# A change to a kernel

A Trainium2 kernel in Tile. Each change is traced through the code before it is run; then its result is given, and at the end why.

## The inputs

From the reference program:

~~~python
D_MODEL = 1024
BATCH = 1
SEQ = 512
DEPTH = 1
HEAD_DIM = 64
NA_HEADS = 8
NB_HEADS = 8
NB_KV_HEADS = 2
GRID_W = 64
NA_KH_MAX = 8
NA_KW = 16
WIN = 128
BLOCK = 128
ROPE_THETA = 10000.0
D_FF = 2816
EPS = 1e-6
WIDTH_A = NA_HEADS * HEAD_DIM
WIDTH_BQ = NB_HEADS * HEAD_DIM
WIDTH_BKV = NB_KV_HEADS * HEAD_DIM
D_IN = 3 * WIDTH_A + WIDTH_BQ + 2 * WIDTH_BKV + 2 * D_MODEL
SPLITS = (WIDTH_A, 2 * WIDTH_A, 3 * WIDTH_A,
          3 * WIDTH_A + WIDTH_BQ,
          3 * WIDTH_A + WIDTH_BQ + WIDTH_BKV,
          3 * WIDTH_A + WIDTH_BQ + 2 * WIDTH_BKV,
          3 * WIDTH_A + WIDTH_BQ + 2 * WIDTH_BKV + D_MODEL)
DEPTH_2 = 2
N_MIXERS = 2
CONV_K = 4
M_INNER = 2 * D_MODEL
M_HEADS = 4
M_DV = M_INNER // M_HEADS
M_DK = M_DV // 2
M_CHUNK = 64
R_WIDTH = 3 * D_MODEL // 2
R_BLOCKS = 8
R_BS = R_WIDTH // R_BLOCKS
LRU_C = 8.0
N_A = (DEPTH_2 + 1) // 2
N_B = DEPTH_2 // 2
_drawn_inputs = setup_inputs
def setup_inputs(seed=0):
    out = dict(first_inputs(seed))
    for name, value in second_inputs(seed + 1).items():
        if name != "x":
            out[name + "_2"] = value
    return out
def setup_inputs(seed=0):
    import zlib
    import numpy as np
    out = dict(_drawn_inputs(seed))
    spreads = {}
    factors = {'ffn1_norm': 3.975,
     'mix_norm': 8.0,
     'na_rpb': 5.038,
     'sink_logit': 8.0,
     'ffn2_norm': 4.755,
     'm_conv_b_2': 3.162,
     'm_b_i_2': 64.0,
     'm_skip_2': 3.59,
     'r_b_a_2': 55.734,
     'r_b_x_2': 29.102,
     'm_norm_w_2': 3.101}
    for name, (base, spread) in spreads.items():
        noise = np.random.default_rng([zlib.crc32(name.encode()), seed]).standard_normal(out[name].shape)
        drawn = base * np.exp(spread * noise) if base else spread * noise
        out[name] = __import__('jax').numpy.asarray(drawn.astype(out[name].dtype))
    for name, factor in factors.items():
        out[name] = (out[name] * factor).astype(out[name].dtype)
    return out
~~~

## The kernel

This version passes the check below. Parts that the changes do not touch are left out, as marked.

~~~python
from contextlib import ExitStack
import concourse.bass as bass
import concourse.tile as tile
from concourse import mybir
from concourse.masks import make_identity
from concourse._compat import with_exitstack
F32 = mybir.dt.float32
F32R = mybir.dt.float32r
AF = mybir.ActivationFunctionType
ALU = mybir.AluOpType
PSUM = bass.MemoryType.PSUM
P = 128
T = 512
D = 1024
KD = D // P
FF = 2816
KF = FF // P
EPS = 1e-6
NEG = -1e30
BIG = 3e38
WU = 1024
BOOST = 75
EVAC = 100
VEC = {}
_n = 0
for _name, _w in (
    ("g1", 8), ("gm", 8), ("g2", 8), ("gf", 8), ("l0", 8), ("l1", 8), ("fin", 8),
    ("mcw", 64), ("mcb", 16), ("mnw", 16), ("msk", 16),
    ("rcw", 48), ("rcb", 12), ("rba", 12), ("rbx", 12), ("lam", 12),
    ("sink", 8), ("bi", 1), ("bf", 1),
):
    VEC[_name] = (_n, _w)
    _n += _w
NVEC = _n
PAD = 414
@with_exitstack
def kernel_body(ctx: ExitStack, tc: tile.TileContext, a, out):
    nc = tc.nc
    V, S, G, PE = nc.vector, nc.scalar, nc.gpsimd, nc.tensor
    cp = ctx.enter_context(tc.tile_pool(name="cp", bufs=1))
    op = ctx.enter_context(tc.tile_pool(name="op", bufs=1))
    ap = ctx.enter_context(tc.tile_pool(name="ap", bufs=62))
    wp = ctx.enter_context(tc.tile_pool(name="wp", bufs=5))
    sp = ctx.enter_context(tc.tile_pool(name="sp", bufs=32))
    hp = ctx.enter_context(tc.tile_pool(name="hp", bufs=KD))
    rp = ctx.enter_context(tc.tile_pool(name="rp", bufs=2))
    vp = ctx.enter_context(tc.tile_pool(name="vp", bufs=5))
    dp = ctx.enter_context(tc.tile_pool(name="dp", bufs=12, space=bass.MemoryType.DRAM))
    pp = ctx.enter_context(tc.tile_pool(name="pp", bufs=4, space=PSUM))
    qp = ctx.enter_context(tc.tile_pool(name="qp", bufs=4, space=PSUM))
    def act_tile(dt=F32):
        return ap.tile([P, T], dt, tag="act", name="act")
    def bank():
        return pp.tile([P, T], F32, tag="bank", name="bank")
    def ctile(dt=F32):
        return ap.tile([P, T], dt, tag="act", name="chain")
    def cbank():
        return qp.tile([P, T], F32, tag="cbank", name="cbank")
    def small(n):
        return sp.tile([P, 16], F32, tag="small", name="small")[:, :n]
    def f(t):
        return t.bitcast(F32)
    vec = cp.tile([P, NVEC + PAD], F32, tag="vec", name="vec")
    S.dma_start(vec[:, :NVEC], a["vec"])
    def vc(name, i=0, n=None):
        o, w = VEC[name]
        return vec[:, o + i : o + i + (1 if n is None else n)]
    ident = cp.tile([P, P], F32, tag="ident", name="ident")
    make_identity(nc, ident)
    ones = op.tile([P, T], F32, tag="ones", name="ones")
    V.memset(ones, 1.0)
    warm = cp.tile([P, 1], F32, tag="warm", name="warm")
    S.activation(warm, ones[:, :1], AF.Silu)
    mhalf = cp.tile([P, 16], F32, tag="mhalf", name="mhalf")
    G.memset(mhalf, -0.5)
    def wload(src, cols=WU, adding=False):
        with tc.high_priority(offset=BOOST * (2 if adding else 1)):
            raw = wp.tile([P, WU], F32, tag="raw", name="raw", bufs=4)
            nc.sync.dma_start(raw[:, :cols], src)
            hi = wp.tile([P, WU], F32R, tag="hi", name="hi")
            S.copy(hi[:, :cols], raw[:, :cols])
            lo = wp.tile([P, WU], F32R, tag="lo", name="lo")
            if adding:
                S.activation(lo[:, :cols], f(hi[:, :cols]), AF.Copy, scale=-1.0)
                G.dma_start(lo[:, :cols], src, accum_op=ALU.add)
                return hi, lo
            V.tensor_tensor(lo[:, :cols], raw[:, :cols], f(hi[:, :cols]), op=ALU.subtract)
        return hi, lo
    with tc.high_priority(offset=1000):
        first = [wload(a["gu1"][0])]
    h = []
    for k in range(KD):
        t = hp.tile([P, T], F32, tag="h", name="h")
        with tc.high_priority(offset=1000):
            nc.sync.dma_start(t, a["xT"][k * P : (k + 1) * P, :])
        h.append(t)
    def mm3(ps, st, mv, start, stop):
        PE.matmul(ps, st[0], mv[0], start=start, stop=False)
        PE.matmul(ps, st[0], mv[1], start=False, stop=False)
        PE.matmul(ps, st[1], mv[0], start=False, stop=stop)
    def cut(pair, sl):
        return pair[0][:, sl], pair[1][:, sl]
    def split(x, mk=act_tile):
        hi = mk(F32R)
        S.copy(hi, x)
        lo = mk(F32R)
        V.tensor_tensor(lo, x, f(hi), op=ALU.subtract)
        return hi, lo
    def rowcol(t):
        return t.rearrange("p (r c) -> p r c", c=64)
    def colrow(t):
        return t.rearrange("p (c r) -> p r c", r=8)
    def operand(x, gain, perm=False):
        xs = []
        for k in range(KD):
            hi, lo = act_tile(F32R), act_tile(F32R)
            xi, hv, lv = (rowcol(x[k]), colrow(hi), colrow(lo)) if perm else (x[k], hi, lo)
            with tc.high_priority(offset=200):
                S.activation(hv, xi, AF.Copy, scale=gain[:, k : k + 1])
                V.scalar_tensor_tensor(lv, xi, gain[:, k : k + 1], f(hv), op0=ALU.mult, op1=ALU.subtract)
            xs.append((hi, lo))
        return xs
    def group(w, xs, ps=None, start=True, stop=True, base=0):
        if ps is None:
            ps = bank()
        n = len(xs)
        for k in range(n):
            c = (base + k) * P
            mm3(ps, cut(w, slice(c, c + P)), xs[k], start and k == 0, stop and k == n - 1)
        return ps
# ... lines 131 to 145 left out
        ps = cbank()
# ... lines 147 to 152 left out
    def rstd(ms):
        rs = small(4)
        V.tensor_scalar(rs, ms, 1.0 / D, EPS, op0=ALU.mult, op1=ALU.add)
        G.tensor_tensor(rs, rs, mhalf[:, :4], op=ALU.pow)
        return rs
    def rows(rs):
        ps = cbank()
        for b in range(4):
            PE.transpose(ps[:, b * P : (b + 1) * P], rs[:, b : b + 1].to_broadcast([P, P]), ident)
        rb = rp.tile([P, T], F32, tag="rb", name="rb")
        V.tensor_copy(rb, ps)
        return rb
    def opening(make, x, perm=False):
        gs = [make(0), make(1)]
        rs = rstd(sumsq(x, perm))
        gs.append(make(2))
        rb = rows(rs)
        gs.append(make(3))
        return gs, rs, rb
    def silu2(ps, rb):
        g = act_tile()
        with tc.high_priority(offset=EVAC):
            V.tensor_tensor(g, ps, rb, op=ALU.mult)
        S.activation(g, g, AF.Silu)
        return g
    def raw_load(parts, adds):
        raw = wp.tile([P, WU], F32, tag="raw", name="raw", bufs=4)
        c = 0
        for src in parts:
            n = src.shape[-1]
            nc.sync.dma_start(raw[:, c : c + n], src)
            c += n
        if adds is not None:
            G.dma_start(raw.rearrange("p (r c) -> p r c", r=2), adds.unsqueeze(1).to_broadcast([P, 2, T]),
                        accum_op=ALU.add)
        return raw
    def wsplit(raw):
        hi = wp.tile([P, WU], F32R, tag="hi", name="hi")
        S.copy(hi, raw)
        lo = wp.tile([P, WU], F32R, tag="lo", name="lo")
        V.tensor_tensor(lo, raw, f(hi), op=ALU.subtract)
        return hi, lo
    class Pair:
        def __init__(self, top, low, wide=False):
            self.top, self.low, self.w, self.wide = top, low, {}, wide
        def load(self):
            top, low = self.top, self.low
            with tc.high_priority(offset=BOOST):
                self.r2 = raw_load([low[:, T:], top[:, :T]], low[:, :T])
                self.r1 = raw_load([top], None)
        def halves(self, raw, one, two):
            hl = wsplit(raw)
            self.w[one], self.w[two] = cut(hl, slice(0, T)), cut(hl, slice(T, WU))
        def first(self):
            with tc.high_priority(offset=BOOST):
                self.halves(self.r1, "a11", "a12")
                self.halves(self.r2, "s1", "s3")
        def sums(self):
            r1, r2 = self.r1, self.r2
            with tc.high_priority(offset=BOOST):
                V.tensor_tensor(r2[:, :T], r2[:, :T], r1[:, :T], op=ALU.add)
                V.tensor_tensor(r2[:, T:], r2[:, :T], r1[:, T:], op=ALU.add)
                self.halves(r2, "s2", "s4")
        def last(self):
            with tc.high_priority(offset=BOOST):
                if self.wide:
                    t = wp.tile([P, WU], F32, tag="raw", name="raw", bufs=4)
                    hi, lo = (wp.tile([P, WU], F32R, tag=n, name=n) for n in ("hi", "lo"))
                else:
                    t, hi, lo = (vp.tile([P, T + 32], dt, tag="v", name="v") for dt in (F32, F32R, F32R))
                nc.sync.dma_start(t[:, :T], self.low[:, T:])
                S.copy(hi[:, :T], t[:, :T])
                V.tensor_tensor(lo[:, :T], t[:, :T], f(hi[:, :T]), op=ALU.subtract)
            self.w["a22"] = cut((hi, lo), slice(0, T))
    HT = T // 2
    L, R = slice(0, HT), slice(HT, T)
    def xhalves(x, gain, rb):
        b = {n: [] for n in ("b11", "b21", "b22", "t1", "t2", "t3", "t4")}
        def step(k):
            xn = []
            for i in (k, k + 4):
                t = act_tile()
                V.scalar_tensor_tensor(t, x[i], gain[:, i : i + 1], rb, op0=ALU.mult, op1=ALU.mult)
                xn.append(t)
            one, two = xn
            b1 = act_tile(F32R)
            S.copy(b1[:, L], one[:, L])
            V.tensor_tensor(b1[:, R], one[:, L], f(b1[:, L]), op=ALU.subtract)
            b["b11"].append((b1[:, L], b1[:, R]))
            b2 = split(two)
            b["b21"].append(cut(b2, L))
            b["b22"].append(cut(b2, R))
            t12, t34 = ctile(), ctile()
            V.tensor_tensor(t12[:, L], one[:, L], one[:, R], op=ALU.subtract)
            V.scalar_tensor_tensor(t12[:, R], t12[:, L], -1.0, two[:, R], op0=ALU.mult, op1=ALU.subtract)
            V.tensor_tensor(t34[:, L], two[:, R], one[:, R], op=ALU.subtract)
            V.scalar_tensor_tensor(t34[:, R], t12[:, R], -1.0, two[:, L], op0=ALU.mult, op1=ALU.subtract)
            for t, n in ((t12, ("t1", "t2")), (t34, ("t3", "t4"))):
                pr = split(t, ctile)
                b[n[0]].append(cut(pr, L))
                b[n[1]].append(cut(pr, R))
        return b, step
    def product(ps, w, xk):
        for k in range(4):
            mm3(ps, cut(w, slice(k * P, k * P + P)), xk[k], k == 0, k == 3)
    def quarters(t):
        return t.rearrange("p (r c) -> p r c", c=HT)
    def twice(t):
        return t.unsqueeze(1).to_broadcast([P, 2, HT])
    def pair_products(pair, b, nxt, between):
        w = pair.w
        if nxt:
            nxt.load()
        m = bank()
        product(m[:, L], w["a11"], b["b11"])
        p1 = ctile()
        with tc.high_priority(offset=EVAC):
            S.copy(p1[:, L], m[:, L])
        c1, c2 = cbank(), cbank()
        product(c1[:, L], w["a12"], b["b21"])
        if nxt:
            nxt.first()
        between(0)
        product(c2[:, L], w["s1"], b["t1"])
        product(c2[:, R], w["s3"], b["t3"])
        product(c1[:, R], w["s2"], b["t2"])
        one, two, v = act_tile(), act_tile(), act_tile()
        with tc.high_priority(offset=EVAC):
            V.tensor_tensor(quarters(one), quarters(c1), twice(p1[:, L]), op=ALU.add)
            V.tensor_tensor(quarters(v), quarters(c2), twice(one[:, R]), op=ALU.add)
            V.scalar_tensor_tensor(two[:, R], c2[:, R], 1.0, v[:, L], op0=ALU.mult, op1=ALU.add)
        between(1)
        c3 = bank()
        product(c3[:, L], w["s4"], b["b22"])
        if nxt:
            nxt.sums()
        product(c3[:, R], w["a22"], b["t4"])
        if nxt:
            nxt.last()
        with tc.high_priority(offset=EVAC):
            V.tensor_tensor(one[:, R], c3[:, L], v[:, L], op=ALU.add)
            V.tensor_tensor(two[:, L], c3[:, R], v[:, R], op=ALU.add)
        return one, two
    def hidden(pair, b, nxt, between):
        g, u = pair_products(pair, b, nxt, between)
        S.activation(g, g, AF.Silu)
        V.scalar_tensor_tensor(u, u, -1.0, g, op0=ALU.mult, op1=ALU.mult)
        return split(u)
    def ffn(x, gain, gu, dn, pre=None):
        xs = operand(x, gain)
        pre = pre or [wload(gu[0])]
        ws = pre
        pre, _, rb = opening(lambda n: group(ws[n] if n < len(ws) else wload(gu[n]), xs, (bank if n < 2 else cbank)()), x)
        def plain(j):
            pg, pu = pre[2 * j : 2 * j + 2] if j < 2 else [group(wload(gu[2 * j + i]), xs) for i in range(2)]
            s = silu2(pg, rb)
            u = act_tile()
            with tc.high_priority(offset=EVAC):
                V.tensor_tensor(u, pu, rb, op=ALU.mult)
            V.tensor_tensor(u, u, s, op=ALU.mult)
            return split(u)
        def down(o, w, base, us):
            ps = group(w, us, base=base)
            with tc.high_priority(offset=EVAC):
                V.scalar_tensor_tensor(x[o], ps, 0.5, x[o], op0=ALU.mult, op1=ALU.add)
        def down_two(o, k0):
            c = slice(k0 * P, k0 * P + T)
            with tc.high_priority(offset=BOOST):
                raw = raw_load([dn[o][:, c], dn[o + 1][:, c]], None)
                return wsplit(raw)
        b, step = xhalves(x, gain, rb)
        pr = [plain(0), plain(1)]
        for k in range(4):
            step(k)
        pr += [plain(2), plain(3)]
        def down_job(j):
            if j >= 20:
                return lambda i: None
            o, got, us = 2 * (j % 4), [], old
            def step(i):
                if i < 0:
                    got.append(down_two(o, 4 * (j // 4 - 1)))
                else:
                    down(o + i, got[0], 4 * i, us)
            return step
        cur = Pair(gu[8], gu[9])
# ... lines 339 to 355 left out
    def mixer(x):
        xs = operand(x, vc("gm", 0, 8), perm=True)
        win = a["win"]
        pre, rs, rb = opening(lambda n: group(wload(win[4 * (n % 2) + n // 2]), xs, (bank if n < 2 else cbank)()), x, True)
        def q_group(i):
            ps = pre[2 * i] if i < 2 else group(wload(win[i]), xs)
            t = act_tile()
            with tc.high_priority(offset=EVAC):
                V.scalar_tensor_tensor(t, ps, 0.125, rb, op0=ALU.mult, op1=ALU.mult)
            return t
        def k_group(i):
            ps = pre[2 * i + 1] if i < 2 else group(wload(win[4 + i]), xs)
            t = act_tile()
            with tc.high_priority(offset=EVAC):
                V.tensor_tensor(t, ps, rb, op=ALU.mult)
            return t
        def v_groups():
            vps = [bank() for _ in range(4)]
            for kk in range(4):
                w = wload(win[8 + kk])
                for b in range(4):
                    for j in range(2):
                        k = 2 * kk + j
                        mm3(vps[b], cut(xs[k], slice(b * P, b * P + P)), cut(w, slice(j * T, (j + 1) * T)),
                            k == 0, k == KD - 1)
            for b in range(4):
                t = vp.tile([P, T + 32], F32, tag="v", name="v")
                with tc.high_priority(offset=EVAC):
                    S.activation(t[:, :T], vps[b], AF.Copy, scale=rs[:, b : b + 1])
                va.append(t)
        rope_t = {}
        def rope_tables():
            for i in range(2):
                t = act_tile()
                S.dma_start(t, a["rope"][i])
                rope_t[i] = t
        def rope(ps, scale):
            t = act_tile()
            with tc.high_priority(offset=EVAC):
                V.scalar_tensor_tensor(rowcol(t), colrow(ps), scale, colrow(rb), op0=ALU.mult, op1=ALU.mult)
            r = act_tile()
            for q in range(4):
                s = q ^ 1
                nc.sync.dma_start(r[32 * q : 32 * q + 32, :], t[32 * s : 32 * s + 32, :])
            V.tensor_tensor(t, t, rope_t[0], op=ALU.mult)
            V.tensor_tensor(r, r, rope_t[1], op=ALU.mult)
            V.tensor_tensor(t, t, r, op=ALU.add)
            return t
        def kb_group():
            rope_tables()
            bk.append(rope(group(wload(win[16]), xs), 1.0))
        def qb_group(i):
            bq.append(rope(group(wload(win[12 + i]), xs), 0.125))
        def vb_group():
            ps = group(wload(win[17]), xs)
            t = act_tile()
            with tc.high_priority(offset=EVAC):
                V.tensor_tensor(rowcol(t), colrow(ps), colrow(rb), op=ALU.mult)
            pv = bank()
            for b in range(4):
                PE.transpose(pv[:, b * P : (b + 1) * P], t[:, b * P : (b + 1) * P], ident)
            vb = act_tile()
            S.copy(vb, pv)
            bv.append(vb)
        def gate(i):
            ps = group(wload(win[i]), xs)
            g = act_tile()
            with tc.high_priority(offset=EVAC):
                V.tensor_tensor(g, ps, rb, op=ALU.mult)
            S.activation(g, g, AF.Tanh, scale=0.5)
            return g
        def branch(br, o2, gts, y):
            w = wload(br[o2])
            for j in range(2):
                ps = group(w, y, base=4 * j)
                g = gts[2 * o2 + j]
                with tc.high_priority(offset=EVAC):
                    V.scalar_tensor_tensor(g, g, 1.0, ps, op0=ALU.add, op1=ALU.mult)
        def softmax(ps, n, e, bt, nm, sm, i, init):
            sx = ctile()
            V.tensor_tensor_reduce(sx[:, :n], ps, bt, scale=-1.0, scalar=init, op0=ALU.add, op1=ALU.min,
                                   accum_out=nm[:, i : i + 1])
            S.activation(e, sx[:, :n], AF.Exp, bias=nm[:, i : i + 1], scale=-1.0, accum_out=sm[:, i : i + 1])
        qc, kc, va, bk, bq, bv, ga, gb, ya, yb = ([] for _ in range(10))
        bias = {}
        def bias_tile(i):
            if i not in bias:
                bias[i] = ctile()
                S.dma_start(bias[i], a["bias"][i])
        def na_scores(i, hf):
# ... lines 446 to 502 left out
        def gqa_consts():
# ... lines 504 to 510 left out
            t = cp.tile([P, 8], F32, tag="nsink", name="nsink")
# ... lines 512 to 556 left out
        def gqa_out(nb, po):
            if not yb:
                yb.extend((act_tile(F32R), act_tile(F32R)) for _ in range(4))
            for i in range(4):
                hv, lv = (colrow(z)[:, 2 * nb : 2 * nb + 2, :] for z in yb[i])
                pi = rowcol(po)[:, 2 * i : 2 * i + 2, :]
                S.copy(hv, pi)
                V.tensor_tensor(lv, pi, f(hv), op=ALU.subtract)
        def add_gate(lst, i):
            lst.append(gate(i))
# ... lines 567 to 578 left out
        def fills(n=1):
            for _ in range(n):
                if fill:
                    fill.pop()()
        its = [(i, hf) for i in range(4) for hf in range(2)]
# ... lines 584 to 617 left out
    mixer(h)
    ffn(h, vc("g2", 0, 8), a["gu2"], a["dn2"])
    def mlstm(x):
        g0 = small(8)
        V.tensor_tensor(g0, vc("gf", 0, 8), vc("l0", 0, 8), op=ALU.mult)
        xs = operand(x, g0)
        with tc.high_priority(offset=BOOST):
            raw = wp.tile([P, WU], F32, tag="raw", name="raw", bufs=4)
            nc.sync.dma_start(raw, a["mif"])
            wf = wp.tile([P, WU], F32R, tag="hi", name="hi")
            S.copy(wf, raw)
            w2, r2 = (z.rearrange("p (k m) -> p k m", m=P)[:, :, 64:] for z in (wf, raw))
            V.tensor_tensor(w2, r2, f(w2), op=ALU.subtract)
        psf = cbank()
        for k in range(KD):
            for i in range(2):
                PE.matmul(psf, wf[:, k * P : (k + 1) * P], xs[k][i], start=k + i == 0, stop=k + i == KD)
        pre = [group(wload(a["mh"][0][0]), xs)]
        s1 = sumsq(x)
        s2 = sumsq(x, gain=vc("gf", 0, 8))
        pre += [group(wload(a["mh"][0][j]), xs) for j in (1, 2)]
        rs1 = rstd(s1)
        ms = small(4)
        V.tensor_tensor(ms, rs1, rs1, op=ALU.mult)
        V.tensor_tensor(ms, ms, s2, op=ALU.mult)
        rs = rstd(ms)
        V.tensor_tensor(rs, rs, rs1, op=ALU.mult)
        rsh = small(4)
        V.tensor_scalar(rsh, rs, 0.5, None, op0=ALU.mult)
        rb = rows(rs)
        neg = cp.tile([P, 64], F32, tag="neg", name="neg")
        V.tensor_scalar(neg, vc("mcw", 0, 64), -1.0, None, op0=ALU.mult)
        nwh = cp.tile([P, 16], F32, tag="nwh", name="nwh")
        V.tensor_copy(nwh, vc("mnw", 0, 16))
        skq = cp.tile([P, 16], F32, tag="skq", name="skq")
        V.tensor_copy(skq, vc("msk", 0, 16))
        R = slice(0, 4)
        gT, em, cT = (cp.tile([P, 16], F32, tag=n, name=n) for n in ("gT", "em", "cT"))
        def row():
            return ctile()[R, :]
        def row_sum(ps):
            t = ctile()
            S.copy(t[0:64, :], ps[64:128, :])
            V.tensor_tensor(t[0:64, :], ps[0:64, :], t[0:64, :], op=ALU.add)
            return t
        def gate_rows():
            it, ft = row(), row()
            pf = row_sum(psf)
            V.tensor_tensor(it, pf[0:4, :], rb[0:4, :], op=ALU.mult)
            V.tensor_scalar(it, it, vc("bi")[R], None, op0=ALU.add)
            V.tensor_tensor(ft, pf[32:36, :], rb[32:36, :], op=ALU.mult)
            V.tensor_scalar(ft, ft, vc("bf")[R], None, op0=ALU.add)
            ps = cbank()
            for b in range(4):
                PE.transpose(ps[:, 4 * b : 4 * b + 4], ft[:, b * P : (b + 1) * P], ident[R, R])
            fT, t = small(16), small(16)
            V.tensor_copy(fT, ps[:, :16])
            V.scalar_tensor_tensor(t, fT, -1.0, fT, op0=ALU.mult, op1=ALU.max)
            S.activation(t, t, AF.Exp, scale=-1.0)
            l = log1p(t, lambda: small(16))
            V.scalar_tensor_tensor(fT, fT, 0.0, l, op0=ALU.min, op1=ALU.subtract)
            ps = cbank()
            for b in range(4):
                PE.transpose(ps[R, b * P : (b + 1) * P], fT[:, 4 * b : 4 * b + 4], ident)
            ct, gt, cm = row(), row(), row()
            V.tensor_tensor_scan(ct, ones[R, :], ps[R, :], 0.0, op0=ALU.mult, op1=ALU.add)
            V.tensor_tensor(gt, it, ct, op=ALU.subtract)
            V.tensor_tensor_scan(cm, ones[R, :], gt, 0.0, op0=ALU.mult, op1=ALU.max)
            V.tensor_tensor(ct, ct, cm, op=ALU.add)
            ps = cbank()
            for i, t in enumerate((gt, ct, cm)):
                for b in range(4):
                    c = 16 * i + 4 * b
                    PE.transpose(ps[:, c : c + 4], t[:, b * P : (b + 1) * P], ident[R, R])
            V.tensor_copy(gT, ps[:, 0:16])
            S.activation(em, ps[:, 16:32], AF.Exp, scale=-1.0)
            V.tensor_copy(cT, ps[:, 32:48])
        def residual():
            rb1 = rows(rs1)
            for k in range(KD):
                V.scalar_tensor_tensor(x[k], x[k], vc("gf", k), rb1, op0=ALU.mult, op1=ALU.mult)
        st = [dict() for _ in range(4)]
        b, step = xhalves(x, g0, rb)
        def pair_of(n, hd, j):
            m = hd + 1 if n == "x" else hd
            c = j + (4 if n == "z" else 0)
            return Pair(a["mh"][m][c], a["mh"][m][c + 1], True)
        def pair_run(jobs):
            cur = pair_of(*jobs[0])
            cur.load()
            cur.first()
            cur.sums()
            cur.last()
            for i, (n, hd, j) in enumerate(jobs):
                if n is None:
                    hd()
                    continue
                more = [q for q in jobs[i + 1 :] if q[0]]
                nxt = pair_of(*more[0]) if more else None
                one, two = pair_products(cur, b, nxt, lambda i: None)
                cur = nxt
                if n == "z":
                    S.activation(one, one, AF.Silu)
                    S.activation(two, two, AF.Silu, scale=-1.0)
                    st[hd].setdefault("z2", []).extend((one, two))
                else:
                    s_ = st[hd + 1]
                    for t, sign in ((one, 1), (two, -1)):
                        hi, lo = act_tile(F32R), act_tile(F32R)
                        S.activation(hi, t, AF.Copy, scale=float(sign))
                        if sign > 0:
                            V.tensor_tensor(lo, t, f(hi), op=ALU.subtract)
                        else:
                            V.scalar_tensor_tensor(lo, t, -1.0, f(hi), op0=ALU.mult, op1=ALU.subtract)
                        s_.setdefault("xm", []).append((hi, lo))
                        s_.setdefault("xr", []).append((t, sign))
        def x_proj(hd):
            xm, xr = [], []
            for j in range(4):
                ps = pre.pop(0) if pre else group(wload(a["mh"][hd][j]), xs)
                t = act_tile()
                with tc.high_priority(offset=EVAC):
                    V.tensor_tensor(t, ps, rb, op=ALU.mult)
                xm.append(split(t))
                xr.append((t, 1))
            st[hd].update(xm=xm, xr=xr)
        def x_conv(hd):
            xc2, xcs = [], []
            for j, (t, sign) in enumerate(st[hd].pop("xr")):
                c = conv(t, "mcw", 16, "mcb", 4 * hd + j, neg if sign < 0 else None)
                S.activation(c, c, AF.Silu)
                xc2.append(c)
                xcs.append(split(c))
            st[hd].update(xc2=xc2, xcs=xcs)
        def v_proj(hd):
            xm = st[hd].pop("xm")
            vps = [bank() for _ in range(4)]
            for kk in range(2):
                w = wload(a["mh"][hd][14 + kk], adding=True)
                for b in range(4):
                    for j in range(2):
                        k = 2 * kk + j
                        mm3(vps[b], cut(xm[k], slice(b * P, b * P + P)), cut(w, slice(j * T, (j + 1) * T)),
                            k == 0, k == 3)
            vt = []
            for b in range(4):
                hi = vp.tile([P, T + 32], F32R, tag="v", name="v")
                lo = act_tile(F32R)
                with tc.high_priority(offset=EVAC):
                    S.copy(hi[:, :T], vps[b])
                    V.tensor_tensor(lo, vps[b], f(hi[:, :T]), op=ALU.subtract)
                G.memset(hi[:, T : T + 2].bitcast(F32), 1.0)
                vt.append((hi, lo))
            st[hd]["v"] = vt
        def qk_proj(hd):
            xcs = st[hd].pop("xcs")
            qk = []
            for i in range(2):
                w = wload(a["mh"][hd][12 + i], adding=True)
                w3 = tuple(z.rearrange("p (k m) -> p k m", k=4) for z in w)
                for m in range(2):
                    ps = bank()
                    for k in range(4):
                        mm3(ps, tuple(z[:, k, m * P : (m + 1) * P] for z in w3), xcs[k], k == 0, k == 3)
                    hi, lo = act_tile(F32R), act_tile(F32R)
                    scale = (1.0 / 16, 1.0)[i]
                    with tc.high_priority(offset=EVAC):
                        S.activation(hi, ps, AF.Copy, scale=scale)
                        V.scalar_tensor_tensor(lo, ps, scale, f(hi), op0=ALU.mult, op1=ALU.subtract)
                    qk.append((hi, lo))
            st[hd]["qk"] = qk
        def o_proj(hd):
            ops = [bank() for _ in range(4)]
            for kk in range(4):
                w = wload(a["mh"][hd][8 + kk])
                for b in range(4):
                    for j in range(2):
                        k = 2 * kk + j
                        mm3(ops[b], cut(xs[k], slice(b * P, b * P + P)), cut(w, slice(j * T, (j + 1) * T)),
                            k == 0, k == KD - 1)
            ot = []
            for b in range(4):
                t = ctile()
                with tc.high_priority(offset=EVAC):
                    S.activation(t, ops[b], AF.Tanh, scale=rsh[:, b : b + 1])
                if hd:
                    d = dp.tile([P, T], F32, tag="og", name="og")
                    nc.sync.dma_start(d, t)
                    t = d
                ot.append(t)
            st[hd]["o"] = ot
        def o_load(hd):
            for b_ in range(4):
                t = act_tile()
                nc.sync.dma_start(t, st[hd]["o"][b_])
                st[hd]["o"][b_] = t
        def scores(hd):
            qk = st[hd].pop("qk")
            ps = cbank()
            for b in range(4):
                c = 4 * b + hd
                PE.transpose(ps[:, b * P : (b + 1) * P], cT[:, c : c + 1].to_broadcast([P, P]), ident)
            cb = ctile()
            V.tensor_copy(cb, ps)
            sm = []
            for s in range(4):
                n = T - s * P
                ps = cbank()
                for k in range(2):
                    mm3(ps[:, :n], cut(qk[2 + k], slice(s * P, s * P + P)), cut(qk[k], slice(s * P, T)), k == 0, k == 1)
                e = ctile()
                V.tensor_scalar(e[:, :n], cb[:, s * P :], gT[:, 4 * s + hd : 4 * s + hd + 1], 0.0,
                                op0=ALU.subtract, op1=ALU.max)
                S.activation(e[:, :n], e[:, :n], AF.Exp, scale=-1.0)
                G.affine_select(e[:, :P], e[:, :P], pattern=[[1, P]], compare_op=ALU.is_ge, fill=0.0,
                                base=0, channel_multiplier=-1)
                V.tensor_tensor(e[:, :n], ps[:, :n], e[:, :n], op=ALU.mult)
                hi, lo = act_tile(F32R), act_tile(F32R)
                S.copy(hi[:, :n], e[:, :n])
                V.tensor_tensor(lo[:, :n], e[:, :n], f(hi[:, :n]), op=ALU.subtract)
                sm.append((hi, lo))
            st[hd]["sm"] = sm
        def numer(hd):
            sm, vt, qp = st[hd].pop("sm"), st[hd].pop("v"), st[hd]["o"]
            s1, s2, dn, ss = small(4), small(4), small(4), small(4)
            for b in range(4):
                pa, pb = cbank(), cbank()
                for s in range(b + 1):
                    wh, wl = cut(sm[s], slice((b - s) * P, (b - s) * P + P))
                    vh, vl = vt[s]
                    for ps, c0, c1, n in ((pa, 0, 256, 256), (pb, 256, 514, 258)):
                        PE.matmul(ps[:, :n], wh, vh[:, c0:c1], start=s == 0, stop=False)
                        PE.matmul(ps[:, :256], wh, vl[:, c0 : c0 + 256], start=False, stop=False)
                        PE.matmul(ps[:, :n], wl, vh[:, c0:c1], start=False, stop=s == b)
                V.tensor_copy(dn[:, b : b + 1], pb[:, 256:257])
                t = qp[b]
                V.scalar_tensor_tensor(t[:, :256], t[:, :256], 1.0, pa[:, :256], op0=ALU.add, op1=ALU.mult,
                                       accum_out=s1[:, b : b + 1])
                V.scalar_tensor_tensor(t[:, 256:], t[:, 256:], 1.0, pb[:, :256], op0=ALU.add, op1=ALU.mult,
                                       accum_out=s2[:, b : b + 1])
            V.tensor_tensor(s1, s1, s2, op=ALU.add)
            V.tensor_scalar(s1, s1, -1.0 / T, None, op0=ALU.mult)
            for b in range(4):
                t = ctile()
                S.activation(t, qp[b], AF.Square, bias=s1[:, b : b + 1], accum_out=ss[:, b : b + 1])
            w_ = small(4)
            V.scalar_tensor_tensor(dn, dn, -1.0, dn, op0=ALU.mult, op1=ALU.max)
            V.tensor_tensor(dn, dn, em.rearrange("p (b h) -> p h b", h=4)[:, hd, :], op=ALU.max)
            V.reciprocal(w_, dn)
            V.tensor_scalar(w_, w_, 0.5, None, op0=ALU.mult)
            V.tensor_tensor(ss, ss, w_, op=ALU.mult)
            V.tensor_tensor(ss, ss, w_, op=ALU.mult)
            V.tensor_scalar(ss, ss, 1.0 / T, EPS, op0=ALU.mult, op1=ALU.add)
            G.tensor_tensor(ss, ss, mhalf[:, :4], op=ALU.pow)
            V.tensor_tensor(w_, w_, ss, op=ALU.mult)
            for b in range(4):
                V.tensor_scalar(qp[b], qp[b], s1[:, b : b + 1], w_[:, b : b + 1], op0=ALU.add, op1=ALU.mult)
        def y_out(hd):
            qp, xc2, z2 = st[hd].pop("o"), st[hd].pop("xc2"), st[hd].pop("z2")
            ys = []
            for j in range(4):
                ps = cbank()
                for b in range(4):
                    PE.transpose(ps[:, b * P : (b + 1) * P], qp[b][:, j * P : (j + 1) * P], ident)
                i = 4 * hd + j
                S.activation(xc2[j], xc2[j], AF.Copy, scale=skq[:, i : i + 1])
                V.scalar_tensor_tensor(xc2[j], ps, nwh[:, i : i + 1], xc2[j], op0=ALU.mult, op1=ALU.add)
                V.tensor_tensor(xc2[j], xc2[j], z2[j], op=ALU.mult)
                ys.append(split(xc2[j], ctile))
            st[hd]["y"] = ys
        def out_proj(hd, o0=0, o1=4):
            ys = st[hd]["y"]
            for o2 in range(o0, o1):
                w = wload(a["mo"][hd][o2], adding=True)
                for j in range(2):
                    ps = group(w, ys, base=4 * j)
                    o = 2 * o2 + j
                    with tc.high_priority(offset=EVAC):
                        V.tensor_tensor(x[o], ps, x[o], op=ALU.add)
        x_proj(0)
        gate_rows()
        x_conv(0)
        for hd in range(4):
            o_proj(hd)
        for k in range(4):
            step(k)
        residual()
        v_proj(0)
        qk_proj(0)
        for hd in range(3):
            z = [("z", hd, 0), ("z", hd, 2)]
            xj = [("x", hd, 0), ("x", hd, 2)]
            scores(hd)
            if hd:
                o_load(hd)
            pair_run(z + [(None, lambda: numer(hd), 0)] + xj)
            y_out(hd)
            v_proj(hd + 1)
            x_conv(hd + 1)
            if hd < 2:
                out_proj(hd)
            else:
                pair_run([("z", 3, 0), ("z", 3, 2)])
            qk_proj(hd + 1)
        scores(3)
        o_load(3)
        out_proj(2, 0, 1)
        numer(3)
        out_proj(2, 1, 3)
        y_out(3)
        out_proj(2, 3, 4)
        out_proj(3)
    def log1p(y, mk):
        z = mk()
        V.tensor_scalar(z, y, 2.0, None, op0=ALU.add)
        V.reciprocal(z, z)
        V.tensor_tensor(z, z, y, op=ALU.mult)
        z2 = mk()
        V.tensor_tensor(z2, z, z, op=ALU.mult)
        p = mk()
        V.tensor_scalar(p, z2, 1.0 / 19, None, op0=ALU.mult)
        for d in range(17, 1, -2):
            V.scalar_tensor_tensor(p, p, 1.0 / d, z2, op0=ALU.add, op1=ALU.mult)
        V.scalar_tensor_tensor(p, p, 1.0, z, op0=ALU.add, op1=ALU.mult)
        V.tensor_scalar(p, p, 2.0, None, op0=ALU.mult)
        return p
    def conv(t, w, nt, b, i, taps=None):
        c = act_tile()
        taps = vc(w, 0, 4 * nt) if taps is None else taps
        def tap(j):
            return taps[:, j * nt + i : j * nt + i + 1]
        V.tensor_scalar(c, t, tap(3), vc(b, i), op0=ALU.mult, op1=ALU.add)
        for j in range(2, -1, -1):
            s = 3 - j
            V.scalar_tensor_tensor(c[:, s:], t[:, : T - s], tap(j), c[:, s:], op0=ALU.mult, op1=ALU.add)
        return c
    mlstm(h)
    def rglru(x):
        xs = operand(x, vc("l1", 0, 8))
        pre, _, rb = opening(lambda j: group(wload(a["rxr"][j]), xs, (bank if j < 2 else cbank)()), x)
# ... lines 958 to 963 left out
        S.activation(t, t, AF.Exp, scale=-1.0)
# ... lines 965 to 967 left out
        V.tensor_tensor(spl, spl, l, op=ALU.add)
        sp4, sp2 = small(12), small(12)
        V.tensor_scalar(sp4, spl, -4.0, None, op0=ALU.mult)
        V.tensor_scalar(sp2, spl, 2.0, None, op0=ALU.mult)
        blocks = ((0, 0), (1, 0), (0, 1), (1, 1), (2, 1), (1, 2), (2, 2))
        st = [dict() for _ in range(4)]
        def x_proj(p):
            xc, xcs = [], []
            for j in range(3):
                i = 3 * p + j
                ps = pre.pop(0) if pre else group(wload(a["rxr"][i]), xs)
                t = act_tile()
                with tc.high_priority(offset=EVAC):
                    V.tensor_tensor(t, ps, rb, op=ALU.mult)
                c = conv(t, "rcw", 12, "rcb", i)
                xc.append(c)
                xcs.append(split(c))
            st[p].update(xc=xc, xcs=xcs)
        def g_proj(p):
            st[p]["z2"] = [silu2(group(wload(a["rg"][3 * p + j]), xs), rb) for j in range(3)]
# ... lines 988 to 1004 left out
        def recur(p):
# ... lines 1006 to 1024 left out
            return ys
        def out_proj(hf, ys, o0=0, o1=KD):
            for o in range(o0, o1):
                ps = group(wload(a["ro"][hf][o], 6 * P), ys)
                with tc.high_priority(offset=EVAC):
                    V.scalar_tensor_tensor(x[o], ps, 0.5, x[o], op0=ALU.mult, op1=ALU.add)
# ... lines 1031 to 1072 left out
def layouts(inputs):
    import numpy as np
    i = {k: np.asarray(v) for k, v in inputs.items()}
    def kt(w):
        k, m = w.shape
        return np.ascontiguousarray(w.reshape(k // P, P, m).transpose(1, 0, 2)).reshape(P, -1)
    def cols(w):
        return [kt(w[:, c : c + P]) for c in range(0, w.shape[1], P)]
    def kpairs(w):
        return [kt(w[k : k + 2 * P]) for k in range(0, w.shape[0], 2 * P)]
# ... lines 1083 to 1089 left out
    a["win"] = np.stack(
        cols(w[:, 0:512]) + cols(w[:, 512:1024]) + kpairs(w[:, 1024:1536])
        + cols(w[:, 1536:2048][:, perm]) + cols(w[:, 2048:2304]) + cols(w[:, 2304:]))
    def two(w):
        c = cols(w)
        return np.stack([np.concatenate(c[j : j + 2], axis=1) for j in range(0, 8, 2)])
# ... lines 1096 to 1145 left out
    def pv(v):
        return v.reshape(-1, P).T
    def head4(v):
        o = np.zeros((P, 1), np.float32)
        o[:4, 0] = v
        return o
    parts = {
# ... lines 1153 to 1158 left out
        "lam": pv(i["r_lam_2"][0]), "sink": np.tile(i["sink_logit"][0][None, :], (P, 1)),
# ... lines 1160 to 1163 left out
def kernel(**inputs):
# ... lines 1165 to 1170 left out
    args = {
        k: nc.dram_tensor(f"in_{k}_dram", v.shape, mybir.dt.from_np(v.dtype), kind="ExternalInput").ap()
        for k, v in lay.items()
    }
    out = nc.dram_tensor("out_0_dram", (T, D), F32, kind="ExternalOutput").ap()
# ... lines 1176 to 1181 left out
~~~

## The check

Each version is built for the chip and then run in the instruction-level simulator with its race detector on. The run must end, and the outputs must be finite and agree with the reference within bounds. A version can fail by a data race, a semaphore race, a deadlock, NaN or inf, wrong values, a read of memory that it has not written, or a refusal by the build. The simulator fills memory that was never written with NaN and refuses most reads of bytes that still belong to an earlier tile. Tile gives a tile its slot at its first write; tiles of one tag take their slots in the order in which the code first writes them, while other ready work may be reordered; a deadlock over slots is found when the kernel is built.

## Change 1, to the kernel above

~~~diff
--- before.py
+++ after.py
@@ -39,13 +39,15 @@
     V, S, G, PE = nc.vector, nc.scalar, nc.gpsimd, nc.tensor
     cp = ctx.enter_context(tc.tile_pool(name="cp", bufs=1))
     op = ctx.enter_context(tc.tile_pool(name="op", bufs=1))
-    ap = ctx.enter_context(tc.tile_pool(name="ap", bufs=62))
+    ap = ctx.enter_context(tc.tile_pool(name="ap", bufs=40))
     wp = ctx.enter_context(tc.tile_pool(name="wp", bufs=5))
     sp = ctx.enter_context(tc.tile_pool(name="sp", bufs=32))
+    gp = ctx.enter_context(tc.tile_pool(name="gp", bufs=2))
     hp = ctx.enter_context(tc.tile_pool(name="hp", bufs=KD))
     rp = ctx.enter_context(tc.tile_pool(name="rp", bufs=2))
+    xp = ctx.enter_context(tc.tile_pool(name="xp", bufs=18))
     vp = ctx.enter_context(tc.tile_pool(name="vp", bufs=5))
-    dp = ctx.enter_context(tc.tile_pool(name="dp", bufs=12, space=bass.MemoryType.DRAM))
+    dp = ctx.enter_context(tc.tile_pool(name="dp", bufs=16, space=bass.MemoryType.DRAM))
     pp = ctx.enter_context(tc.tile_pool(name="pp", bufs=4, space=PSUM))
     qp = ctx.enter_context(tc.tile_pool(name="qp", bufs=4, space=PSUM))
     def act_tile(dt=F32):
@@ -53,7 +55,7 @@
     def bank():
         return pp.tile([P, T], F32, tag="bank", name="bank")
     def ctile(dt=F32):
-        return ap.tile([P, T], dt, tag="act", name="chain")
+        return xp.tile([P, T], dt, tag="chain", name="chain")
     def cbank():
         return qp.tile([P, T], F32, tag="cbank", name="cbank")
     def small(n):
@@ -276,11 +278,12 @@
         product(c2[:, L], w["s1"], b["t1"])
         product(c2[:, R], w["s3"], b["t3"])
         product(c1[:, R], w["s2"], b["t2"])
-        one, two, v = act_tile(), act_tile(), act_tile()
+        t = gp.tile([P, 2 * T], F32, tag="four", name="four")
+        v = act_tile()
         with tc.high_priority(offset=EVAC):
-            V.tensor_tensor(quarters(one), quarters(c1), twice(p1[:, L]), op=ALU.add)
-            V.tensor_tensor(quarters(v), quarters(c2), twice(one[:, R]), op=ALU.add)
-            V.scalar_tensor_tensor(two[:, R], c2[:, R], 1.0, v[:, L], op0=ALU.mult, op1=ALU.add)
+            V.tensor_tensor(quarters(t)[:, 0:4:3], quarters(c1), twice(p1[:, L]), op=ALU.add)
+            V.tensor_tensor(quarters(v), quarters(c2), twice(t[:, 3 * HT :]), op=ALU.add)
+            V.scalar_tensor_tensor(t[:, 3 * HT :], c2[:, R], 1.0, v[:, L], op0=ALU.mult, op1=ALU.add)
         between(1)
         c3 = bank()
         product(c3[:, L], w["s4"], b["b22"])
@@ -290,9 +293,8 @@
         if nxt:
             nxt.last()
         with tc.high_priority(offset=EVAC):
-            V.tensor_tensor(one[:, R], c3[:, L], v[:, L], op=ALU.add)
-            V.tensor_tensor(two[:, L], c3[:, R], v[:, R], op=ALU.add)
-        return one, two
+            V.tensor_tensor(t[:, HT : 3 * HT], c3, v, op=ALU.add)
+        return t[:, :T], t[:, T:]
     def hidden(pair, b, nxt, between):
         g, u = pair_products(pair, b, nxt, between)
         S.activation(g, g, AF.Silu)
@@ -385,8 +387,9 @@
                 va.append(t)
         rope_t = {}
         def rope_tables():
+            both = gp.tile([P, 2 * T], F32, tag="four", name="four")
             for i in range(2):
-                t = act_tile()
+                t = both[:, i * T : (i + 1) * T]
                 S.dma_start(t, a["rope"][i])
                 rope_t[i] = t
         def rope(ps, scale):
@@ -417,9 +420,15 @@
             vb = act_tile()
             S.copy(vb, pv)
             bv.append(vb)
+        room = []
         def gate(i):
             ps = group(wload(win[i]), xs)
-            g = act_tile()
+            if i < 20:
+                if not room:
+                    room.append(gp.tile([P, 2 * T], F32, tag="four", name="four"))
+                g = room[0][:, (i - 18) * T : (i - 17) * T]
+            else:
+                g = act_tile()
             with tc.high_priority(offset=EVAC):
                 V.tensor_tensor(g, ps, rb, op=ALU.mult)
             S.activation(g, g, AF.Tanh, scale=0.5)
@@ -645,12 +654,12 @@
         rsh = small(4)
         V.tensor_scalar(rsh, rs, 0.5, None, op0=ALU.mult)
         rb = rows(rs)
-        neg = cp.tile([P, 64], F32, tag="neg", name="neg")
-        V.tensor_scalar(neg, vc("mcw", 0, 64), -1.0, None, op0=ALU.mult)
         nwh = cp.tile([P, 16], F32, tag="nwh", name="nwh")
         V.tensor_copy(nwh, vc("mnw", 0, 16))
         skq = cp.tile([P, 16], F32, tag="skq", name="skq")
         V.tensor_copy(skq, vc("msk", 0, 16))
+        neg = cp.tile([P, 64], F32, tag="neg", name="neg")
+        V.tensor_scalar(neg, vc("mcw", 0, 64), -1.0, None, op0=ALU.mult)
         R = slice(0, 4)
         gT, em, cT = (cp.tile([P, 16], F32, tag=n, name=n) for n in ("gT", "em", "cT"))
         def row():
@@ -699,48 +708,49 @@
         st = [dict() for _ in range(4)]
         b, step = xhalves(x, g0, rb)
         def pair_of(n, hd, j):
-            m = hd + 1 if n == "x" else hd
             c = j + (4 if n == "z" else 0)
-            return Pair(a["mh"][m][c], a["mh"][m][c + 1], True)
+            return Pair(a["mh"][hd][c], a["mh"][hd][c + 1], True)
         def pair_run(jobs):
-            cur = pair_of(*jobs[0])
+            todo = [q for q in jobs if isinstance(q, tuple)]
+            cur = pair_of(*todo.pop(0))
             cur.load()
             cur.first()
             cur.sums()
             cur.last()
-            for i, (n, hd, j) in enumerate(jobs):
-                if n is None:
-                    hd()
+            for q in jobs:
+                if not isinstance(q, tuple):
+                    q()
                     continue
-                more = [q for q in jobs[i + 1 :] if q[0]]
-                nxt = pair_of(*more[0]) if more else None
+                n, hd, _ = q
+                nxt = pair_of(*todo.pop(0)) if todo else None
                 one, two = pair_products(cur, b, nxt, lambda i: None)
                 cur = nxt
-                if n == "z":
-                    S.activation(one, one, AF.Silu)
-                    S.activation(two, two, AF.Silu, scale=-1.0)
-                    st[hd].setdefault("z2", []).extend((one, two))
-                else:
-                    s_ = st[hd + 1]
-                    for t, sign in ((one, 1), (two, -1)):
-                        hi, lo = act_tile(F32R), act_tile(F32R)
-                        S.activation(hi, t, AF.Copy, scale=float(sign))
-                        if sign > 0:
-                            V.tensor_tensor(lo, t, f(hi), op=ALU.subtract)
-                        else:
-                            V.scalar_tensor_tensor(lo, t, -1.0, f(hi), op0=ALU.mult, op1=ALU.subtract)
-                        s_.setdefault("xm", []).append((hi, lo))
-                        s_.setdefault("xr", []).append((t, sign))
-        def x_proj(hd):
+                for t, sign in ((one, 1), (two, -1)):
+                    if n == "z":
+                        z = act_tile()
+                        S.activation(z, t, AF.Silu, scale=float(sign))
+                        st[hd].setdefault("z2", []).append(z)
+                        continue
+                    hi, lo = act_tile(F32R), act_tile(F32R)
+                    S.activation(hi, t, AF.Copy, scale=float(sign))
+                    if sign > 0:
+                        V.tensor_tensor(lo, t, f(hi), op=ALU.subtract)
+                    else:
+                        V.scalar_tensor_tensor(lo, t, -1.0, f(hi), op0=ALU.mult, op1=ALU.subtract)
+                    st[hd].setdefault("xm", []).append((hi, lo))
+                    st[hd].setdefault("xr", []).append((t, sign))
+        def x_first():
             xm, xr = [], []
             for j in range(4):
-                ps = pre.pop(0) if pre else group(wload(a["mh"][hd][j]), xs)
-                t = act_tile()
+                ps = pre.pop(0) if pre else group(wload(a["mh"][0][j]), xs)
+                if j % 2 == 0:
+                    four = gp.tile([P, 2 * T], F32, tag="four", name="four")
+                t = four[:, j % 2 * T : j % 2 * T + T]
                 with tc.high_priority(offset=EVAC):
                     V.tensor_tensor(t, ps, rb, op=ALU.mult)
                 xm.append(split(t))
                 xr.append((t, 1))
-            st[hd].update(xm=xm, xr=xr)
+            st[0].update(xm=xm, xr=xr)
         def x_conv(hd):
             xc2, xcs = [], []
             for j, (t, sign) in enumerate(st[hd].pop("xr")):
@@ -797,27 +807,25 @@
                             k == 0, k == KD - 1)
             ot = []
             for b in range(4):
-                t = ctile()
+                t = act_tile()
                 with tc.high_priority(offset=EVAC):
                     S.activation(t, ops[b], AF.Tanh, scale=rsh[:, b : b + 1])
-                if hd:
-                    d = dp.tile([P, T], F32, tag="og", name="og")
-                    nc.sync.dma_start(d, t)
-                    t = d
-                ot.append(t)
+                d = dp.tile([P, T], F32, tag="og", name="og")
+                nc.sync.dma_start(d, t)
+                ot.append(d)
             st[hd]["o"] = ot
         def o_load(hd):
-            for b_ in range(4):
+            for i in range(4):
                 t = act_tile()
-                nc.sync.dma_start(t, st[hd]["o"][b_])
-                st[hd]["o"][b_] = t
+                nc.sync.dma_start(t, st[hd]["o"][i])
+                st[hd]["o"][i] = t
         def scores(hd):
             qk = st[hd].pop("qk")
             ps = cbank()
             for b in range(4):
                 c = 4 * b + hd
                 PE.transpose(ps[:, b * P : (b + 1) * P], cT[:, c : c + 1].to_broadcast([P, P]), ident)
-            cb = ctile()
+            cb = act_tile()
             V.tensor_copy(cb, ps)
             sm = []
             for s in range(4):
@@ -825,7 +833,7 @@
                 ps = cbank()
                 for k in range(2):
                     mm3(ps[:, :n], cut(qk[2 + k], slice(s * P, s * P + P)), cut(qk[k], slice(s * P, T)), k == 0, k == 1)
-                e = ctile()
+                e = act_tile()
                 V.tensor_scalar(e[:, :n], cb[:, s * P :], gT[:, 4 * s + hd : 4 * s + hd + 1], 0.0,
                                 op0=ALU.subtract, op1=ALU.max)
                 S.activation(e[:, :n], e[:, :n], AF.Exp, scale=-1.0)
@@ -883,7 +891,7 @@
                 S.activation(xc2[j], xc2[j], AF.Copy, scale=skq[:, i : i + 1])
                 V.scalar_tensor_tensor(xc2[j], ps, nwh[:, i : i + 1], xc2[j], op0=ALU.mult, op1=ALU.add)
                 V.tensor_tensor(xc2[j], xc2[j], z2[j], op=ALU.mult)
-                ys.append(split(xc2[j], ctile))
+                ys.append(split(xc2[j]))
             st[hd]["y"] = ys
         def out_proj(hd, o0=0, o1=4):
             ys = st[hd]["y"]
@@ -894,31 +902,32 @@
                     o = 2 * o2 + j
                     with tc.high_priority(offset=EVAC):
                         V.tensor_tensor(x[o], ps, x[o], op=ALU.add)
-        x_proj(0)
+        x_first()
         gate_rows()
-        x_conv(0)
         for hd in range(4):
             o_proj(hd)
-        for k in range(4):
-            step(k)
+            step(hd)
         residual()
         v_proj(0)
+        x_conv(0)
+        pair_run([("z", 0, 0), ("z", 0, 2)])
         qk_proj(0)
         for hd in range(3):
-            z = [("z", hd, 0), ("z", hd, 2)]
-            xj = [("x", hd, 0), ("x", hd, 2)]
+            nx = hd + 1
             scores(hd)
-            if hd:
-                o_load(hd)
-            pair_run(z + [(None, lambda: numer(hd), 0)] + xj)
+            o_load(hd)
+            xj = [("x", nx, 0), ("x", nx, 2)]
+            if hd == 0:
+                pair_run([xj[0], lambda: numer(0), xj[1]])
+            else:
+                pair_run([("z", hd, 0), ("z", hd, 2), lambda: numer(hd)] + xj
+                         + ([("z", 3, 0), ("z", 3, 2)] if hd == 2 else []))
             y_out(hd)
-            v_proj(hd + 1)
-            x_conv(hd + 1)
+            v_proj(nx)
+            x_conv(nx)
             if hd < 2:
                 out_proj(hd)
-            else:
-                pair_run([("z", 3, 0), ("z", 3, 2)])
-            qk_proj(hd + 1)
+            qk_proj(nx)
         scores(3)
         o_load(3)
         out_proj(2, 0, 1)
~~~

### Trace

1. Hunks in order.
- Pools: `ap` tag "act" 62→40 slots; new `gp` (2 slots), new `xp` (18); DRAM `dp` 12→16.
- `ctile`: moves to `xp`, tag "chain".
- `pair_products` (two hunks): `one`, `two` become halves of one [P,1024] "four" tile `t`; the last two adds merge into one.
- `rope_tables`: both tables in one "four" tile.
- `gate`: gates 18 and 19 in one "four" tile `room`.
- `neg` is written after `skq`.
- `pair_of`/`pair_run`: x jobs carry their own head; z output is copied to an "act" tile. `x_first` writes into two "four" tiles.
- `o_proj`: "act" tile, all four heads go to DRAM (16 "og" tiles). `o_load` renames an index.
- `scores` `cb`, `e`, and `y_out` split: "chain" → "act".
- Schedule: `step(hd)` follows `o_proj(hd)`; `x_conv(0)` follows `v_proj(0)`; z jobs move; for hd == 2 the list ends with `("z", 3, 0), ("z", 3, 2)`.

2. SBUF space per partition. Before: 62 × 2 KiB = 124 KiB. After: 40 × 2 + 18 × 2 + 2 × 4 = 80 + 36 + 8 = 124 KiB. The total is unchanged. "og": 4 heads × 4 = 16 tiles.

3. Values in `pair_products`, with quarters q0..q3 of `t`, 256 columns each.
- `quarters(t)[:, 0:4:3]` has shape [P,2,256]: q0 = c1.L + p1 (old `one.L`), q3 = c1.R + p1 (old temporary `one.R`). The step is 768 elements inside the 1024-element row.
- `v` = c2 + twice(q3), as before.
- `t[:, 3*HT:]` = c2.R + v.L, the old `two.R`. Does it destroy q3 too early? The previous line reads q3 into `v`, and Tile tracks that read before this write. Nothing later needs the old q3.
- `t[:, HT:3*HT]` = c3 + v gives q1 = c3.L + v.L (old `one.R`) and q2 = c3.R + v.R (old `two.L`). One PSUM input, VectorE, fp32.
- `t[:, :T]` = q0,q1 and `t[:, T:]` = q2,q3 match `one` and `two`. All four quarters are written before return.

4. Indices in `pair_run`. Old x job: `m = hd + 1`, `st[hd + 1]`. New: `("x", nx, j)` with `a["mh"][hd]`, `st[hd]`, the same weights and dict. `todo.pop(0)` gives the next tuple in order. The Silu uses `scale=float(sign)`, 1 then −1, as before. `z2` for head 0 is now filled before the loop, for head 3 in trip hd=2, both before their `y_out`. `xhalves` uses its own `b`; all four `step` calls precede the first `pair_run`.

5. "four" in `ffn` and `mixer`. `hidden` ends with `split(u)`, the last reader of `t`, directly after each pair, so two slots rotate. In `mixer`, `both` and `room` take two tiles; `gate` indices start at 18, since `win` has 4+4+4+4+2 = 18 entries before the gates, so `(i-18)*T` is 0 or 512. The callers in `ffn` and `mixer` are left out and are not guessed at.

6. "four" in `mlstm`, before the loop. `x_first` takes tile A (j=0,1) and B (j=2,3): both slots. Their last readers are the `conv(t, ...)` calls in `x_conv(0)`. `x_conv(0)` stands before `pair_run([("z",0,0),("z",0,2)])`, so A and B are read before the third tile is needed. Outside `pair_products`, each z tile is read only by `S.activation(z, t, AF.Silu, ...)` and frees at once.

7. Trips hd=0 and hd=1.
- hd=0: x(1,0), numer, x(1,2) take two tiles. `st[hd].setdefault("xr", []).append((t, sign))` keeps both until `x_conv(1)`, and no further "four" tile is asked for before it.
- hd=1: z(1,0), z(1,2) come and go; x(2,0), x(2,2) hold both slots; `x_conv(2)` then frees them. The count never exceeds 2.

8. Trip hd=2. The job list is z(2,0), z(2,2), numer(2), x(3,0), x(3,2), z(3,0), z(3,2).
- After x(3,2) both slots are held: X0 and X2 sit in `st[3]["xr"]`, last read by `x_conv(3)`, which the code places after the whole `pair_run`, `y_out(2)` and `v_proj(3)`.
- z(3,0) asks for a third tile Z. Its first write, `V.tensor_tensor(quarters(t)[:, 0:4:3], ...)`, needs a slot, so it waits for `x_conv(3)` to finish reading X0 (j=0,1).
- In the old code `pair_run([("z",3,0),("z",3,2)])` stood after `x_conv(hd+1)`, and the outputs were "act" tiles.

9. Can `x_conv(3)` be pulled ahead, since ready work may be reordered? It begins with `c = act_tile()` and `V.tensor_scalar(c, t, tap(3), ...)`, a first write of tag "act". Tiles of one tag are first written in code order, so every "act" tile written earlier in the code must be first written before `c`.
- In z(3,0), `v = act_tile()` is first written by `V.tensor_tensor(quarters(v), quarters(c2), twice(t[:, 3 * HT :]), ...)`. It reads q3 of Z, so it depends on Z's first write.
- The `z = act_tile()` tiles of that job read Z as well.
- The cycle: Z's first write needs X0's slot → X0 is released after `conv` reads it → `conv`'s first read of X0 is the first write of `c` → `c` comes after `v` in "act" order → `v` needs Z's first write.
- X2 is held the same way by j=2,3. No printed line copies `xr` out of the "four" tile: the `hi`, `lo` copies feed `xm` only.
The cycle does not depend on timing. It is a deadlock over slots, which the build finds.

10. Remaining slot counts, briefly.
- "chain", 18 slots: per `step`, `t12`, `t34` and four split tiles; 16 split tiles stay live in `b`. At step 3, 12 are held, plus `t12`, `t34`, plus 2 = 16; `t12` frees, 2 more are written: peak 17 to 18. During pairs, 16 + `p1` = 17; `numer`'s Square scratch makes at most 18. `gate_rows` precedes the steps. This fits, with almost no margin.
- "act", 40 slots: `b11` 4 and `b2` 8 hold 12 through `mlstm`. At `scores(hd)`: xc2 4, v-lo 4, qk 8, sm growing to 8, `cb`, `e` give 12+4+4+8+2+8 = 38; for hd=0, z2 adds 4, giving 42 at the last s. Correction: at s=3, `qk` is last read by the matmuls, which write only PSUM; before the last `hi`, `lo` only 6 sm tiles are held, 12+4+4+4+8+2+6 = 40, and `qk` frees after those matmuls. It fits exactly. Any shortfall here or in the unprinted `ffn` and `mixer` lines would also be a slot deadlock.

11. Reads and order. Head 0 gates now go through DRAM: `nc.sync.dma_start(d, t)` writes, `o_load(0)` reads, both on pool tiles that Tile tracks. `neg` is written before any `x_conv`. `residual()` overwrites `x` after the four `step` reads.

12. Weighing. Space, values and indices hold (steps 2 to 4). Step 9 gives a cycle on every schedule: two "four" slots held by x(3,0) and x(3,2), a third needed by z(3,0), and the release placed behind that job by the "act" order. It is met at build, before any simulated fault. The forecast is a deadlock over slots.

Verdict before the run: it deadlocks (chance of passing: 5 in 100).

### Result

The version deadlocked.

~~~text
DeadlockException: Deadlock detected!
Tile four_14195 (needed by I-14197, InstTensorTensor from kernel.py::284) is waiting for a slot of tag 'four' (without tag= or offset=, a tile's tag is its name) of pool 'gp' (bufs=2); all of that tag's slots are held by four_13935, four_14065.
Tile cbank_14342 (needed by I-14343, InstMatmult from kernel.py::889) is waiting for a slot of tag 'cbank' (without tag= or offset=, a tile's tag is its name) of pool 'qp' (bufs=4); all of that tag's slots are held by cbank_14137, cbank_14138, cbank_14257, cbank_14258.
Tile hi_14822 (needed by I-14823, InstTensorCopy from kernel.py::83) is waiting for a slot of tag 'hi' (without tag= or offset=, a tile's tag is its name) of pool 'wp' (bufs=5); all of that tag's slots are held by hi_14396, hi_14427, hi_14518, hi_14559, hi_14679.
Tile bank_14392 (needed by I-14413, InstMatmult from kernel.py::100) is waiting for a slot of tag 'bank' (without tag= or offset=, a tile's tag is its name) of pool 'pp' (bufs=4); all of that tag's slots are held by bank_14200, bank_14312, bank_14390, bank_14391.
Tile raw_15008 (needed by I-15009, InstDMACopy from kernel.py::81) is waiting for a slot of tag 'raw' (without tag= or offset=, a tile's tag is its name) of pool 'wp' (bufs=4); all of that tag's slots are held by raw_14820, raw_14855, raw_14938, raw_14973.
If the tiles on a line above must be live at the same time, raise bufs= for their tag or give some of them another tag.
  line 1185, in kernel: with tile.TileContext(nc) as tc:
~~~

## Trying a fix

Steps 8 and 9 found this fault. four_14195, needed at line 284, is the tile of z(3,0); four_13935 and four_14065 are those of x(3,0) and x(3,2), held in "xr". With x(3,0) and x(3,2) ahead of them, the z(3) jobs have to follow `x_conv(3)` but precede `qk_proj(3)`.

~~~diff
--- before.py
+++ after.py
@@ -921,6 +921,5 @@
                 pair_run([xj[0], lambda: numer(0), xj[1]])
             else:
-                pair_run([("z", hd, 0), ("z", hd, 2), lambda: numer(hd)] + xj
-                         + ([("z", 3, 0), ("z", 3, 2)] if hd == 2 else []))
+                pair_run([("z", hd, 0), ("z", hd, 2), lambda: numer(hd)] + xj)
             y_out(hd)
             v_proj(nx)
@@ -928,4 +927,6 @@
             if hd < 2:
                 out_proj(hd)
+            else:
+                pair_run([("z", 3, 0), ("z", 3, 2)])
             qk_proj(nx)
         scores(3)
~~~

`x_conv(3)` frees both "four" slots before z(3,0). "act" then holds 12 `b`, 8 `ys`, 4 v-lo, 4 `xc2` and 8 `xcs`, 36 in all; four z tiles reach 40 at most, since `v` frees first. The last products release `b`, which leaves room for `qk`. The main risk is a second slot shortage in the tail or in `rglru`, whose left-out lines now have 40 "act" and 18 "chain" slots. Chance of passing: 80 in 100.

The patched version passed the check.

The patch cures the fault and keeps the "four" tiles; z(3,0) no longer shares a `pair_run` with x(3,2), so loading its weights under that job's `nxt` is given up. "have to ... precede `qk_proj(3)`" is not shown: its four products fit four banks and then free `xcs`. No second shortage appeared in `rglru`, and the patched version was not run on a chip.

## Why change 1 failed

Tile's rule, not a skill page, decides the case: tiles of one tag get their slots at first writes in code order, so a reader that opens a later "act" tile cannot overtake an earlier one. Before the change the pair outputs were among 62 "act" tiles, and the z jobs of head 3 followed `x_conv`. The cycle follows from the code's dependencies and slot count, so no runnable program exists.

On a chip. The build stops while the instructions are being ordered, so no program exists and nothing reaches a chip.

The trace in hindsight. The forecast was right. Steps 8 and 9 decided it, by the real cause, and the patched version bears them out.

One phrase in step 10 is false: "hold 12 through `mlstm`". Those tiles are last read by the final pair job and are free at `scores(3)`. The step did not count that call: xc2 4, z2 4, v-lo 4, qk 8, `ys` 8, `cb` and `e` 2, sm 8 give 38.

The pass shows that the slots suffice once the z jobs are moved, also in the left-out lines of `ffn` and `mixer`, which step 5 did not guess at. Step 1 is wrong that `cb`, `e` and the `y_out` split went from "chain" to "act": the old `ctile` already had `tag="act"`, with only `name="chain"`, so their tag did not change; the forecast does not rest on it.

To carry over. When a change moves a function's outputs into a tag with few slots and reorders its calls, list for each call which tiles of that tag are still held and where their last reader stands. If that reader stands after the waiting call in the code, and it or anything it depends on needs that call's result or first writes a tile of a tag also written by that call, check for a cycle.
